# A change to a kernel

A Trainium2 kernel in Tile. Each change is traced through the code before it is run; then its result is given, and at the end why.

## The inputs

From the reference program:

~~~python
D_MODEL = 1024
BATCH = 1
SEQ = 512
DEPTH = 2
GRID_W = 64
CTX_LEN = 256
N_MIXERS = 3
N_HEADS = 16
N_KV_HEADS = 4
HEAD_DIM = 64
Q_PER_KV = N_HEADS // N_KV_HEADS
WINDOW = 128
ATTN_BLOCK = 128
ATTN_SCALE = HEAD_DIM ** -0.5
ROPE_BASE = 10000.0
ROPE_FREQS = HEAD_DIM // 4
CHUNK = 128
GMLP_WIDTH = D_MODEL
GMLP_GROUPS = 8
GMLP_GROUP_DIM = GMLP_WIDTH // GMLP_GROUPS
CONV_WIDTH = 3
N_EXPERTS = 16
N_EXPERT_GROUPS = 4
EXPERTS_PER_GROUP = N_EXPERTS // N_EXPERT_GROUPS
TOP_K = 2
D_EXPERT = 512
MOE_BLOCK = 128
ALPHA = (2 * DEPTH) ** 0.25
BETA = (8 * DEPTH) ** -0.25
LN_EPS = 1e-5
kernel_name = "hybrid_dit_interleaved_moe"
_drawn_inputs = setup_inputs
def setup_inputs(seed: int = 0) -> dict:
    key = jax.random.key(seed)
    keys = jax.random.split(key, 32)
    kgen = (keys[i] for i in range(32))
    D = D_MODEL
    def nrm(shape, scale):
        return jax.random.normal(next(kgen), shape, jnp.float32) * scale
    n_a = len(range(0, DEPTH, N_MIXERS))
    n_b = len(range(1, DEPTH, N_MIXERS))
    n_c = len(range(2, DEPTH, N_MIXERS))
    qkv_width = (N_HEADS + 2 * N_KV_HEADS) * HEAD_DIM
    return {
        "x": nrm((BATCH, SEQ, D), 1.0),
        "c": nrm((BATCH, D), 1.0),
        "ctx": nrm((BATCH, CTX_LEN, D), 1.0),
        "c_ctx": nrm((D,), 1.0),
        "w_mod": nrm((DEPTH, D, 6 * D), 0.5 * D ** -0.5),
        "b_mod": nrm((DEPTH, 6 * D), 0.02),
        "ln1_g": 1.0 + nrm((DEPTH, D), 0.02),
        "ln1_b": nrm((DEPTH, D), 0.02),
        "ln2_g": 1.0 + nrm((DEPTH, D), 0.02),
        "ln2_b": nrm((DEPTH, D), 0.02),
        "router_w": nrm((D, N_EXPERTS), D ** -0.5),
        "router_bias": nrm((N_EXPERTS,), 0.01),
        "moe_w1": nrm((DEPTH, N_EXPERTS, D, D_EXPERT), D ** -0.5),
        "moe_w3": nrm((DEPTH, N_EXPERTS, D, D_EXPERT), D ** -0.5),
        "moe_w2": nrm((DEPTH, N_EXPERTS, D_EXPERT, D), BETA * D_EXPERT ** -0.5),
        "a_w_qkv": nrm((n_a, D, qkv_width), D ** -0.5),
        "a_w_o": nrm((n_a, N_HEADS * HEAD_DIM, D), BETA * (N_HEADS * HEAD_DIM) ** -0.5),
        "a_sink": nrm((n_a, N_HEADS), 0.5),
        "b_w_in": nrm((n_b, D, 2 * GMLP_WIDTH), D ** -0.5),
        "b_b_in": nrm((n_b, 2 * GMLP_WIDTH), 0.02),
        "b_ln_g": 1.0 + nrm((n_b, GMLP_WIDTH), 0.02),
        "b_ln_b": nrm((n_b, GMLP_WIDTH), 0.02),
        "b_w_s": nrm((n_b, GMLP_GROUPS, CHUNK, CHUNK), 0.5 * CHUNK ** -0.5),
        "b_b_s": 1.0 + nrm((n_b, CHUNK, GMLP_GROUPS), 0.02),
        "b_w_out": nrm((n_b, GMLP_WIDTH, D), BETA * GMLP_WIDTH ** -0.5),
        "c_w_in": nrm((n_c, D, 3 * D), D ** -0.5),
        "c_w_conv": nrm((n_c, CONV_WIDTH, D), CONV_WIDTH ** -0.5),
        "c_w_out": nrm((n_c, D, D), BETA * D ** -0.5),
    }
def setup_inputs(seed=0):
    import zlib
    import numpy as np
    out = dict(_drawn_inputs(seed))
    spreads = {}
    factors = {'ctx': 5.907,
     'b_mod': 3.123,
     'a_sink': 64.0,
     'b_b_in': 8.0,
     'b_ln_g': 64.0,
     'b_ln_b': 64.0,
     'b_b_s': 38.935,
     'router_bias': 2.708}
    for name, (base, spread) in spreads.items():
        noise = np.random.default_rng([zlib.crc32(name.encode()), seed]).standard_normal(out[name].shape)
        drawn = base * np.exp(spread * noise) if base else spread * noise
        out[name] = jnp.asarray(drawn.astype(out[name].dtype))
    for name, factor in factors.items():
        out[name] = (out[name] * factor).astype(out[name].dtype)
    return out
~~~

## The kernel

This version passes the check below. Parts that the changes do not touch are left out, as marked.

~~~python
import math
from contextlib import ExitStack
import concourse.bass as bass
import concourse.tile as tile
from concourse import mybir
from concourse._compat import with_exitstack
F32 = mybir.dt.float32
F32R = mybir.dt.float32r
BF = mybir.dt.bfloat16
I32 = mybir.dt.int32
AF = mybir.ActivationFunctionType
OP = mybir.AluOpType
AX = mybir.AxisListType
ALPHA = 4.0 ** 0.25
EPS = 1e-5
D = 1024
T = 512
NT = 4
E = 16
NEG = -1.0e30
OOB = 16384.0
NS, NP, NU = 28, 12, 8
C_ID, C_MP, C_MN, C_COS, C_SIN, C_IOTA, C_TRI, C_SEL, C_SELX, C_T16, C_PAIR, C_MISC = (
    0, 128, 256, 384, 640, 896, 1024, 1152, 1280, 1408, 1664, 1680)
C_END = 1712
def make_consts():
    import numpy as np
    a = np.zeros((128, C_END), np.float32)
    i = np.arange(128)
    a[:, C_ID:C_ID + 128] = np.eye(128)
    a[:, C_MP:C_MP + 128] = np.where(i[None, :] < i[:, None], NEG, 0.0)
    a[:, C_MN:C_MN + 128] = np.where(i[None, :] > i[:, None], NEG, 0.0)
    tok = np.arange(T)
    fr = np.power(np.float32(10000.0), -np.arange(16, dtype=np.float32) / np.float32(16))
    ar = (tok // 64).astype(np.float32)[:, None] * fr[None, :]
    ac = (tok % 64).astype(np.float32)[:, None] * fr[None, :]
    ang = np.concatenate([ar, ar, ac, ac], -1).astype(np.float32)
    cos, sin = np.cos(ang), np.sin(ang)
    sgn = np.tile(np.concatenate([-np.ones(16), np.ones(16)]), 2)[None, :]
    a[:, C_COS:C_COS + 256] = cos.reshape(4, 128, 64).transpose(1, 0, 2).reshape(128, 256)
    a[:, C_SIN:C_SIN + 256] = (sin * sgn).reshape(4, 128, 64).transpose(1, 0, 2).reshape(128, 256)
    a[:, C_IOTA:C_IOTA + 128] = i[None, :]
    a[:, C_TRI:C_TRI + 128] = (i[:, None] < i[None, :])
    a[:, C_SEL:C_SEL + 128] = (i % 32 == 0)[:, None]
    a[:, C_SELX:C_SELX + 128] = (i % 32 == 16)[:, None]
    j = np.arange(16)
    a[:, C_T16:C_T16 + 256] = (j[None, :] <= j[:, None]).astype(np.float32).reshape(1, 256)
    j = np.arange(4)
    a[:, C_PAIR:C_PAIR + 16] = (j[None, :] < j[:, None]).astype(np.float32).reshape(1, 16)
    a[:, C_MISC] = i
    a[:, C_MISC + 1:C_MISC + 5] = j[None, :]
    return a
@with_exitstack
def hybrid_kernel(ctx: ExitStack, tc: tile.TileContext, A, out, dbg=None, stop=None):
    nc = tc.nc
    dbg = dbg or {}
    V, SC, PE, GP, SP = nc.vector, nc.scalar, nc.tensor, nc.gpsimd, nc.sync
    cst = ctx.enter_context(tc.tile_pool(name="cst", bufs=1))
    S = ctx.enter_context(tc.tile_pool(name="s", bufs=NS))
    XP = ctx.enter_context(tc.tile_pool(name="xp", bufs=6))
    sm = ctx.enter_context(tc.tile_pool(name="sm", bufs=1))
    ps = ctx.enter_context(tc.tile_pool(name="ps", bufs=2, space=bass.MemoryType.PSUM))
    dr = ctx.enter_context(tc.tile_pool(name="dr", bufs=1, space=bass.MemoryType.DRAM))
    pass
    uid = [0]
    def nid():
        uid[0] += 1
        return uid[0]
    def slot(shape, dt=F32, nm="s"):
        return S.tile(shape, dt, name=f"{nm}{nid()}", tag="s")
    def xslot(shape, dt=F32, nm="x"):
        return XP.tile(shape, dt, name=f"{nm}{nid()}", tag="x")
    def pslot():
        return PP[0].tile([128, 640], F32, name=f"P{nid()}", tag="P")
    def hslot(shape, dt=F32, nm="h"):
        return PP[0].tile(shape, dt, name=f"{nm}{nid()}", tag="h")
    def uslot(shape, dt=F32, nm="u"):
        return PP[0].tile(shape, dt, name=f"{nm}{nid()}", tag="u")
    def psA():
        return ps.tile([128, 1024], F32, name=f"pa{nid()}", tag="A", bufs=2)
    def psB():
        return ps.tile([128, 512], F32, name=f"pb{nid()}", tag="B", bufs=2)
    def psT(dt=F32):
        return ps.tile([128, 512], dt, name=f"pt{nid()}", tag="T", bufs=2)
    def small(shape, dt=F32, nm="m", bufs=2):
        return sm.tile(shape, dt, name=f"{nm}_{nid()}", tag=nm, bufs=bufs)
    def tt2(shape, dt=F32, nm="t"):
        return sm.tile(shape, dt, name=f"{nm}_{nid()}", tag="t2", bufs=9)
# ... lines 89 to 96 left out
    def moe_pieces(l):
        r = []
        for e in range(E):
            r += [("moe", l, e, j) for j in range(8)]
            if e:
                r += [("moe", l, e - 1, j) for j in range(8, 12)]
        return r + [("moe", l, E - 1, j) for j in range(8, 12)]
# ... lines 104 to 108 left out
    KSPLIT = ("qkv", "wo", "moe", "winv", "winu", "wout")
    raws, pairs = {}, {}
    issued, nsplit = [0], [0]
    LS, LR = [4], [8]
    limit = [pos["moe", 0, E - 1, 11] + 1]
    def issue(n):
        while issued[0] < min(n, limit[0]):
            p = pieces[issued[0]]
            src = A[p[0]]
            for q in p[1:]:
                src = src[q]
            t = slot([128, 1024], F32, "raw")
            SP.dma_start(t, src)
            raws[p] = t
            issued[0] += 1
    def split(src):
        hi = slot([128, 1024], F32R, "wh")
        lo = slot([128, 1024], F32R, "wl")
        SC.copy(hi, src)
        V.tensor_sub(lo, src, hi.bitcast(F32))
        return hi, lo
    def ensure_split(n):
        while nsplit[0] < min(n, limit[0]):
            p = pieces[nsplit[0]]
            if p[0] not in KSPLIT:
                if nsplit[0] not in used:
                    return
            else:
                issue(nsplit[0] + 1)
                pairs[p] = split(raws[p])
            nsplit[0] += 1
    used = set()
    def raw(*p):
        i = pos[p]
        used.add(i)
        issue(i + 1)
        return raws[p]
    def hl(*p):
        ensure_split(pos[p] + 1)
        return pairs[p]
    def adv(*p):
        i = pos[p]
        issue(i + 1 + LR[0])
        ensure_split(i + 1 + LS[0])
        issue(i + 1 + LS[0] + LR[0])
    cc = cst.tile([128, C_END], F32, name="cc")
    SC.dma_start(cc, A["consts"])
    cvec = cst.tile([128, 16], F32, name="cvec")
    SC.dma_start(cvec, A["cvec"])
    bcol = cst.tile([128, 2, 32], F32, name="bcol")
    SC.dma_start(bcol, A["bcol"])
    sinkv = cst.tile([128, 16], F32, name="sinkv")
    SC.dma_start(sinkv, A["sink"].to_broadcast([128, 16]))
    rb = cst.tile([128, 16], F32, name="rb")
    SC.dma_start(rb, A["rbias"].to_broadcast([128, 16]))
    rw = cst.tile([128, 8, 16], F32, name="rw")
    SC.dma_start(rw, A["rw"])
    binu = cst.tile([128, 8], F32, name="binu")
    SC.dma_start(binu, A["binu"])
    lncol = cst.tile([128, 2, 4, 8], F32, name="lncol")
    SC.dma_start(lncol, A["lncol"])
    onesf = cst.tile([128, 128], F32, name="onesf")
    GP.memset(onesf, 1.0)
    idf = cc[:, C_ID:C_ID + 128]
    cs = cst.tile([128, 8, 32], F32, name="cs")
    SC.activation(cs[:, :, 0:16], cvec[:, 0:8, None].to_broadcast([128, 8, 16]), AF.Silu)
    SC.activation(cs[:, :, 16:32], cvec[:, 8:16, None].to_broadcast([128, 8, 16]), AF.Silu)
    sel2 = cst.tile([128, 2], F32R, name="sel2")
    V.tensor_copy(sel2[:, 0:1], cc[:, C_SEL:C_SEL + 1])
    V.tensor_copy(sel2[:, 1:2], cc[:, C_SELX:C_SELX + 1])
    idr = cst.tile([128, 128], F32R, name="idr")
    V.tensor_copy(idr, idf)
    idb = cst.tile([128, 128], BF, name="idb")
    V.tensor_copy(idb, idf)
    mk = cst.tile([128, 2, 128], BF, name="mk")
    V.tensor_copy(mk.rearrange("p a b -> p (a b)"), cc[:, C_MP:C_MP + 256])
    iotab = cst.tile([128, 128], BF, name="iotab")
    V.tensor_copy(iotab, cc[:, C_IOTA:C_IOTA + 128])
    trib = cst.tile([128, 128], BF, name="trib")
    V.tensor_copy(trib, cc[:, C_TRI:C_TRI + 128])
    onesb = cst.tile([128, 128], BF, name="onesb")
    V.memset(onesb, 1.0)
    selr = cst.tile([128, 128], F32R, name="selr")
    V.tensor_copy(selr, cc[:, C_SEL:C_SEL + 128])
    nsink = cst.tile([128, 16], F32, name="nsink")
    V.tensor_scalar(nsink, sinkv, -1.0, None, op0=OP.mult)
    mdr = dr.tile([8, D], F32, name="mdr")
    hdr = dr.tile([T, D], F32, name="hdr")
    zdr = [dr.tile([T, D], F32, name=f"zdr{l}") for l in range(2)]
    mcol = [cst.tile([128, 32, 2], F32, name=f"mcol{l}") for l in range(2)]
    gacc = {}
    def gemv(l, j):
        w = raw("mod", l, j)
        if j % 4 == 0:
            gacc[l] = psB()
        p = gacc[l]
        c0 = (j // 2 % 2) * 256
        for k in range(4):
            PE.matmul(p[32 * k:32 * k + 32, c0:c0 + 256], cs[:, (j % 2) * 4 + k, :], w[:, k * 256:(k + 1) * 256],
                      start=(j % 2 == 0), stop=(j % 2 == 1), skip_group_check=True)
        adv("mod", l, j)
        if j % 4 < 3:
            return
        n = j // 4
        ph = tt2([128, 512], F32R, "gph")
        pl = tt2([128, 512], F32R, "gpl")
        SC.copy(ph, p)
        V.tensor_sub(pl, p, ph.bitcast(F32))
        if n in (0, 1, 2, 3, 6, 7, 8, 9):
            q = psT()
            for c in range(4):
                PE.matmul(q[:, 2 * c:2 * c + 2], ph[:, c * 128:(c + 1) * 128], sel2, start=(c == 0), stop=False,
                          skip_group_check=True)
                PE.matmul(q[:, 2 * c:2 * c + 2], pl[:, c * 128:(c + 1) * 128], sel2, start=False, stop=True,
                          skip_group_check=True)
            c0 = (n if n < 4 else n - 2) * 4
            m = mcol[l][:, c0:c0 + 4, :]
            V.tensor_tensor(m, q[:, 0:8].rearrange("p (c t) -> p c t", t=2),
                            bcol[:, l, c0:c0 + 4, None].to_broadcast([128, 4, 2]), op=OP.add)
            if n in (2, 3, 8, 9):
                V.tensor_scalar(m, m, 1.0, None, op0=OP.add)
        if n >= 4:
            q = psT()
            PE.matmul(q, selr, ph, start=True, stop=False)
            PE.matmul(q, selr, pl, start=False, stop=True)
            bm = tt2([1, 512], F32, "gb")
            SC.dma_start(bm, A["bmod"][l:l + 1, n * 512:(n + 1) * 512])
            r = tt2([1, 512], F32, "gr")
            V.tensor_add(r, q[0:1, :], bm)
            row = l * 4 + (n - 4) // 2
            SC.dma_start(mdr[row:row + 1, (n % 2) * 512:(n % 2) * 512 + 512], r)
    def load_row(ap, nm="row", alloc=slot):
        t = alloc([128, D], F32, nm)
        SC.dma_start(t, ap.to_broadcast([128, D]))
        return t
    LS[0], LR[0] = 4, 14
    for j in range(16):
        gemv(0, j)
    dump("mcol", mcol[0][:, 0:16].rearrange("p a b -> p (a b)"))
    def hsplit(src, hi, lo, k, col, n):
        g, b = mcol[0][:, 8 + k, col:col + 1], mcol[0][:, k, col:col + 1]
        tmp = tt2([128, 512], F32, "ht")[:, :n]
        V.tensor_scalar(tmp, src, g, b, op0=OP.mult, op1=OP.add)
        SC.activation(hi, src, AF.Identity, bias=b, scale=g)
        V.tensor_sub(lo, tmp, hi.bitcast(F32))
    cT, hT = {}, {}
    att = ExitStack()
    PP = [att.enter_context(tc.tile_pool(name="ph", bufs=8))]
# ... lines 257 to 272 left out
    def proj(p, h, i, w, c):
        r = slice(i * 128, (i + 1) * 128)
        for j in range(4):
            wh, wl = hl(w, 4 * c + j)
            for kk in range(2):
                k = 2 * j + kk
                hh, hlo = h[k]
                o = slice(kk * 512, kk * 512 + 512)
                PE.matmul(p, hh[:, r], wh[:, o], start=(k == 0), stop=False)
                PE.matmul(p, hh[:, r], wl[:, o], start=False, stop=False)
                PE.matmul(p, hlo[:, r], wh[:, o], start=False, stop=(k == 7))
# ... lines 284 to 304 left out
    def flush():
        while todo:
            todo.pop(0)()
# ... lines 308 to 321 left out
        V.tensor_tensor(kl, kv_, kh.bitcast(F32), op=OP.subtract)
        def tail():
            for s, src in ((0, kh), (1, kl)):
                pt = psT(F32R)
                for g in range(4):
                    PE.transpose(pt[:, g * 128:(g + 1) * 128], src[:, g].rearrange("p a d -> p (a d)"), idr)
                pv = pt.bitcast(F32).rearrange("p (g n) -> p g n", g=4)
                cp = SC.copy if s == 0 else V.tensor_copy
                if i < 4:
                    for b in range(2):
                        cp(kT[s][b][:, :, i * 128:(i + 1) * 128], pv[:, 2 * b:2 * b + 2])
                else:
                    cp(kTc[s][:, :, (i - 4) * 128:(i - 3) * 128], pv)
# ... lines 335 to 339 left out
    def gem(n):
        for _ in range(n):
            if nmod[0] < 96:
                gemv(nmod[0] // 48, nmod[0] % 48)
                nmod[0] += 1
# ... lines 345 to 356 left out
        def tail():
            for s in range(2):
                pt = psT(F32R)
                for h in range(4):
                    PE.transpose(pt[:, h * 128:(h + 1) * 128], qbs[s][:, h].rearrange("p a d -> p (a d)"), idr)
                (SC.copy if s == 0 else V.tensor_copy)(qT[c, t][:, s * 4:s * 4 + 4, :],
                                                       pt.bitcast(F32).rearrange("p (g n) -> p g n", g=4))
# ... lines 364 to 372 left out
    OT = {}
    LR[0] = 6
    def att_unit(t, p, prev):
# ... lines 376 to 379 left out
        P = {}
# ... lines 381 to 412 left out
        for _ in pv:
            pass
        return P, list(range(lo, hi)) + [4, 5]
    def att_pv(t, p, P, kbs):
# ... lines 417 to 419 left out
        for i, kb in enumerate(kbs):
            tl = slot([128, 2, 512], F32, "PT")
            for a in range(2):
# ... lines 423 to 426 left out
                if a == 0:
                    yield
            def mm(i=i, kb=kb, tl=tl):
                for a in range(2):
                    g = 2 * p + a
                    PE.matmul(po[a * 64:(a + 1) * 64, :], Vt[kb // 3][:, kb % 3, g * 64:(g + 1) * 64], tl[:, a, :],
                              start=(i == 0), stop=(i == nb - 1), skip_group_check=True)
# ... lines 434 to 442 left out
    PP[0] = att.enter_context(tc.tile_pool(name="pp", bufs=NP))
# ... lines 444 to 449 left out
    for _ in att_pv(*prev):
# ... lines 451 to 455 left out
    PP[0] = ctx.enter_context(tc.tile_pool(name="pu", bufs=NU))
    def ln_stats(z, w):
# ... lines 458 to 462 left out
        v = small([128, 3], F32, w + "nv")
        V.tensor_scalar(v[:, 0:1], mv[:, 1:2], EPS, None, op0=OP.add)
        y = small([128, 1], F32, w + "ny")
        yi = y.bitcast(I32)
        V.tensor_scalar(yi, v[:, 0:1].bitcast(I32), 1, None, op0=OP.arith_shift_right)
        V.tensor_scalar(yi, yi, -1, 0x5F3759DF, op0=OP.mult, op1=OP.add)
        V.tensor_scalar(v[:, 1:2], v[:, 0:1], 0.25, None, op0=OP.mult)
        V.tensor_scalar(v[:, 2:3], v[:, 0:1], 0.0625, None, op0=OP.mult)
        u = small([128, 1], F32, w + "nu")
        for i in range(3):
            V.scalar_tensor_tensor(u, y, v[:, i:i + 1], y, op0=OP.mult, op1=OP.mult)
            V.scalar_tensor_tensor(y, u, -3.0, y, op0=OP.add, op1=OP.mult)
        V.tensor_scalar(y, y, -0.125, None, op0=OP.mult)
        nmr = small([128, 1], F32, w + "nm")
        V.scalar_tensor_tensor(nmr, mv[:, 0:1], -1.0, y, op0=OP.mult, op1=OP.mult)
        return y, nmr
    RT = {}
    def ln1_rows(l):
        ga = load_row(mdr[l * 4:l * 4 + 1, :], alloc=uslot)
        G = load_row(mdr[l * 4 + 2:l * 4 + 3, :], alloc=uslot)
        B = load_row(mdr[l * 4 + 1:l * 4 + 2, :], alloc=uslot)
        g1 = load_row(A["ln1_g"][l:l + 1, :], alloc=uslot)
        b1 = load_row(A["ln1_b"][l:l + 1, :], alloc=uslot)
        t = uslot([128, D], F32, "row")
        GP.tensor_mul(t, G, b1)
        GP.tensor_add(B, B, t)
        GP.tensor_add(B, B, b1)
        V.scalar_tensor_tensor(G, G, 1.0, g1, op0=OP.add, op1=OP.mult)
        SC.mul(g1, g1, ALPHA)
        SC.mul(b1, b1, ALPHA)
# ... lines 493 to 497 left out
        rwg = small([128, 8, 16], F32, "rwg", 1)
        V.tensor_tensor(rwg, rw, gc[:, :, None].to_broadcast([128, 8, 16]), op=OP.mult)
        p = psT()
        for k in range(8):
            PE.matmul(p[:, 0:16], onesf, rwg[:, k, :], start=(k == 0), stop=(k == 7))
        q = psT()
        for k in range(8):
            PE.matmul(q[:, 0:16], bc[:, k:k + 1].to_broadcast([128, 128]), rw[:, k, :], start=(k == 0), stop=(k == 7))
        R = {}
        R["rwg"] = rwg
        R["se"] = small([128, 16], F32, "Rse", 1)
        R["be"] = small([128, 16], F32, "Rbe", 1)
        V.tensor_copy(R["se"], p[:, 0:16])
        V.tensor_copy(R["be"], q[:, 0:16])
        R["sel"] = small([128, 4, 16], BF, "Rsel", 1)
        R["aux"] = small([128, 4, 16, 8], BF, "Raux", 1)
        R["key"] = small([128, 4, 16], F32, "Rkey", 1)
        R["gi"] = small([128, 16], I32, "Rgi", 1)
        R["g"] = small([128, 16], F32, "Rg", 1)
        GP.tensor_copy(R["aux"][:, :, :, 0], cc[:, C_MISC:C_MISC + 1, None].to_broadcast([128, 4, 16]))
        GP.tensor_copy(R["aux"][:, :, :, 1], cc[:, C_MISC + 1:C_MISC + 5, None].to_broadcast([128, 4, 16]))
        GP.memset(R["aux"][:, :, :, 2], 1.0)
        GP.memset(R["aux"][:, :, :, 6:8], 0.0)
        RT[l] = R
        return ga, g1, b1, G, B
    def out_half(name, n, lh, z, x, ga, t, p):
        for j in range(4):
            wh, wl = hl(name, 4 * n + j)
            for i in range(2):
                c = j * 2 + i
                o = slice(i * 512, i * 512 + 512)
                PE.matmul(p, lh(t, c, 0), wh[:, o], start=(c == 0), stop=False)
                PE.matmul(p, lh(t, c, 0), wl[:, o], start=False, stop=False)
                PE.matmul(p, lh(t, c, 1), wh[:, o], start=False, stop=(c == 7))
        ns = slice(n * 512, n * 512 + 512)
        V.tensor_mul(z[:, ns], p, ga[:, ns])
        V.scalar_tensor_tensor(z[:, ns], x[:, ns], ALPHA, z[:, ns], op0=OP.mult, op1=OP.add)
    def logits(l, z, n, lg):
        pt = psT()
        for k in range(4):
            PE.transpose(pt[:, k * 128:(k + 1) * 128], z[:, n * 512 + k * 128:n * 512 + (k + 1) * 128], idf)
        zt = tt2([128, 512], F32, "zt")
        SC.copy(zt, pt)
        for k in range(4):
            PE.matmul(lg, zt[:, k * 128:(k + 1) * 128], RT[l]["rwg"][:, n * 4 + k, :], start=(n + k == 0),
                      stop=(n + k == 4), skip_group_check=True)
    def route(l, t, lg, rstd, nmr):
        R = RT[l]
        pair = cc[:, C_PAIR:C_PAIR + 16].rearrange("p (a b) -> p a b", a=4)
        u = small([128, 16], F32, "ru")
        V.scalar_tensor_tensor(u, R["se"], nmr, R["be"], op0=OP.mult, op1=OP.add)
        V.scalar_tensor_tensor(u, lg, rstd, u, op0=OP.mult, op1=OP.add)
        s = small([128, 16], F32, "rs")
        SC.activation(s, u, AF.Sigmoid)
# ... lines 552 to 554 left out
        eq = small([128, 4, 4, 4], F32, "req")
        sj = ss[:, :, None, :].to_broadcast([128, 4, 4, 4])
        si = ss[:, :, :, None].to_broadcast([128, 4, 4, 4])
        V.tensor_tensor(gt, sj, si, op=OP.is_gt)
        V.tensor_tensor(eq, sj, si, op=OP.is_equal)
        V.tensor_tensor(eq, eq, pair[:, None, :, :].to_broadcast([128, 4, 4, 4]), op=OP.mult)
        V.tensor_add(gt, gt, eq)
        rank = small([128, 4, 4], F32, "rrk")
        V.tensor_reduce(rank, gt, axis=AX.X, op=OP.add)
        sel = small([128, 4, 4], F32, "rse")
        w2 = small([128, 4, 4], F32, "rw2")
        V.scalar_tensor_tensor(w2, rank, 1.5, ss, op0=OP.is_lt, op1=OP.mult)
        gs = small([128, 4], F32, "rgs")
        V.tensor_reduce(gs, w2, axis=AX.X, op=OP.add)
        gg = small([128, 4, 4], F32, "rgg")
        ge = small([128, 4, 4], F32, "rge")
        gj = gs[:, None, :].to_broadcast([128, 4, 4])
        gi = gs[:, :, None].to_broadcast([128, 4, 4])
        V.tensor_tensor(gg, gj, gi, op=OP.is_gt)
        V.tensor_tensor(ge, gj, gi, op=OP.is_equal)
        V.tensor_mul(ge, ge, pair)
        V.tensor_add(gg, gg, ge)
        rg = small([128, 4], F32, "rrg")
        V.tensor_reduce(rg, gg, axis=AX.X, op=OP.add)
        win = small([128, 4], F32, "rwn")
        V.tensor_scalar(win, rg, 0.5, None, op0=OP.is_lt)
        V.scalar_tensor_tensor(sel, rank, 1.5, win[:, :, None].to_broadcast([128, 4, 4]), op0=OP.is_lt, op1=OP.mult)
        sel16 = sel.rearrange("p a b -> p (a b)")
        V.tensor_copy(R["sel"][:, t, :], sel16)
        pp = psB()[:, :16]
        PE.matmul(pp, trib, R["sel"][:, t, :], start=True, stop=(t == 0))
        for a in range(t):
            PE.matmul(pp, onesb, R["sel"][:, a, :], start=False, stop=(a == t - 1))
        g = small([128, 16], F32, "rg")
        den = small([128, 1], F32, "rdn")
        V.scalar_tensor_tensor(g, s, 1.0, sel16, op0=OP.mult, op1=OP.mult, accum_out=den)
        V.reciprocal(den, den)
        V.tensor_scalar(g, g, den, None, op0=OP.mult)
        for i in range(3):
            V.tensor_copy(R["aux"][:, t, :, 3 + i], g)
            if i < 2:
                V.tensor_sub(g, g, R["aux"][:, t, :, 3 + i])
        V.scalar_tensor_tensor(R["key"][:, t, :], pp, 1.0, sel16, op0=OP.add, op1=OP.mult)
        V.tensor_scalar(R["key"][:, t, :], R["key"][:, t, :], -1.0, None, op0=OP.add)
    def slot_index(r, n, gi, g):
        ix = small([128, 6], F32, "six")[:, :n]
        iv = small([128, 6], F32, "siv")[:, :n]
        V.scalar_tensor_tensor(ix, r[:, :, 1], 128.0, r[:, :, 0], op0=OP.mult, op1=OP.add)
        V.tensor_scalar(iv, r[:, :, 2], -OOB, OOB, op0=OP.mult, op1=OP.add)
        V.tensor_add(gi, ix, iv)
        V.tensor_add(g, r[:, :, 3], r[:, :, 4])
        V.tensor_add(g, g, r[:, :, 5])
    def slots(l, e0, e1):
        R = RT[l]
        n = e1 - e0
        p = psB()
        for i in range(n):
            for t in range(4):
                oh = small([128, 128], BF, "oh", 6)
                V.tensor_scalar(oh, iotab, R["key"][:, t, e0 + i:e0 + i + 1], None, op0=OP.is_equal)
                PE.matmul(p[:, i * 8:i * 8 + 8], oh, R["aux"][:, t, e0 + i, :], start=(i == 0 and t == 0),
                          stop=(t == 3), skip_group_check=True)
        r = small([128, 6, 8], F32, "sr")[:, :n]
        V.tensor_copy(r.rearrange("p a b -> p (a b)"), p[:, :n * 8])
        slot_index(r, n, R["gi"][:, e0:e1], R["g"][:, e0:e1])
    def gather(gi):
        xg = uslot([128, D], F32, "xg")
        GP.memset(xg, 0.0)
        GP.indirect_dma_start(out=xg, out_offset=None, in_=hdr,
                              in_offset=bass.IndirectOffsetOnAxis(ap=gi, axis=0),
                              bounds_check=T - 1, oob_is_err=False)
        return xg
    def to_xT(xg):
        xt = [uslot([128, 8, 128], F32R, "xt") for _ in range(2)]
        for a in range(2):
            pt = psT()
            for k in range(4):
                c = (a * 4 + k) * 128
                PE.transpose(pt[:, k * 128:(k + 1) * 128], xg[:, c:c + 128], idf)
            d = slice(a * 4, a * 4 + 4)
            pv = pt.rearrange("p (k n) -> p k n", k=4)
            SC.copy(xt[0][:, d, :], pv)
            V.tensor_sub(xt[1][:, d, :], pv, xt[0][:, d, :].bitcast(F32))
        return xt
    def gemm1(xt, get, adv):
        p = psA()
        for k in range(8):
            w = get(k)
            for a, b in ((0, 0), (0, 1), (1, 0)):
                for n in range(2):
                    ns = slice(n * 512, n * 512 + 512)
                    PE.matmul(p[:, ns], xt[a][:, k, :], w[b][:, ns], start=(k == 0 and a + b == 0),
                              stop=(k == 7 and a == 1))
            adv(k)
        return p
    def glu(p):
        s = tt2([128, 512], F32, "si")
        SC.activation(s, p[:, :512], AF.Silu)
        V.tensor_mul(s, s, p[:, 512:])
        return s
    def to_hT(s):
        pt = psT()
        for k in range(4):
            PE.transpose(pt[:, k * 128:(k + 1) * 128], s[:, k * 128:(k + 1) * 128], idf)
        hh = tt2([128, 512], F32R, "hh")
        hlo = tt2([128, 512], F32R, "hl")
        SC.copy(hh, pt)
        V.tensor_sub(hlo, pt, hh.bitcast(F32))
        return hh, hlo
    def scatter(l, py, g, gi, gf):
        ys = uslot([128, D], F32, "ys")
        for n in range(2):
            ns = slice(n * 512, n * 512 + 512)
            V.scalar_tensor_tensor(ys[:, ns], py[n], g, gf[:, ns], op0=OP.mult, op1=OP.mult)
        GP.indirect_dma_start(out=zdr[l], out_offset=bass.IndirectOffsetOnAxis(ap=gi, axis=0), in_=ys,
                              in_offset=None, bounds_check=T - 1, oob_is_err=False, compute_op=OP.add)
    def gemm2(ht, get, adv):
        py = [psB(), psB()]
        for k in range(4):
            w = get(8 + k)
            for a, b in ((0, 0), (0, 1), (1, 0)):
                for n in range(2):
                    PE.matmul(py[n], ht[a][:, k * 128:(k + 1) * 128], w[b][:, n * 512:n * 512 + 512],
                              start=(k == 0 and a + b == 0), stop=(k == 3 and a == 1))
            adv(8 + k)
        return py
    def moe(l):
        R = RT[l]
        gf = load_row(mdr[l * 4 + 3:l * 4 + 4, :], alloc=xslot)
        slots(l, 0, 1)
        xg = gather(R["gi"][:, 0:1])
        slots(l, 1, 4)
        for a in range(1, 4):
            slots(l, 4 * a, 4 * a + 4)
        xt = to_xT(xg)
        overflow_plan(l)
        pend = None
        LS[0], LR[0] = 6, 8
        def fin():
            e, ht = pend
            py = gemm2(ht, lambda j: hl("moe", l, e, j), lambda j: adv("moe", l, e, j))
            scatter(l, py, R["g"][:, e:e + 1], R["gi"][:, e:e + 1], gf)
        for e in range(E):
            if e + 1 < E:
                xg = gather(R["gi"][:, e + 1:e + 2])
            p = gemm1(xt, lambda j: hl("moe", l, e, j), lambda j: adv("moe", l, e, j))
            s = glu(p)
            if e + 1 < E:
                xt = to_xT(xg)
            if pend:
                fin()
            pend = (e, to_hT(s))
        fin()
        overflow(l, gf)
        limit[0] = len(pieces)
    def overflow_plan(l):
        R = RT[l]
        pp = psB()[:, :16]
        for t in range(4):
            PE.matmul(pp, onesb, R["sel"][:, t, :], start=(t == 0), stop=(t == 3))
        ov = small([128, 16], F32, "oov", 1)
        t1 = small([128, 16], F32, "ot1", 1)
        V.tensor_scalar(ov, pp, 128.5, None, op0=OP.is_gt)
        for lim in (256.5, 384.5):
            V.tensor_scalar(t1, pp, lim, None, op0=OP.is_gt)
            V.tensor_add(ov, ov, t1)
        cum = small([128, 16], F32, "ocum", 1)
        q = tt2([128, 16, 16], F32, "oq")
        V.tensor_tensor(q, cc[:, C_T16:C_T16 + 256].rearrange("p (a b) -> p a b", a=16),
                        ov[:, None, :].to_broadcast([128, 16, 16]), op=OP.mult)
        V.tensor_reduce(cum, q, axis=AX.X, op=OP.add)
        iota7 = cc[:, C_IOTA:C_IOTA + 7]
        L = tt2([128, 7, 16], F32, "oL")
        V.tensor_tensor(L, cum[:, None, :].to_broadcast([128, 7, 16]), iota7[:, :, None].to_broadcast([128, 7, 16]),
                        op=OP.is_le)
        eb = small([128, 8], F32, "oeb", 1)
        jb = small([128, 8], F32, "ojb", 1)
        V.tensor_reduce(eb[:, 0:7], L, axis=AX.X, op=OP.add)
        V.tensor_scalar(eb[:, 0:7], eb[:, 0:7], 15.0, None, op0=OP.min)
        V.tensor_tensor(L, L, ov[:, None, :].to_broadcast([128, 7, 16]), op=OP.mult)
        V.tensor_reduce(jb[:, 0:7], L, axis=AX.X, op=OP.add)
        V.tensor_sub(jb[:, 0:7], iota7, jb[:, 0:7])
        V.tensor_scalar(jb[:, 0:7], jb[:, 0:7], 1.0, -128.0, op0=OP.add, op1=OP.mult)
        ints = small([128, 8], I32, "oint", 1)
        V.tensor_copy(ints[:, 0:7], eb[:, 0:7])
        V.tensor_copy(ints[:, 7:8], cum[:, 15:16])
        R["eb"], R["jb"], R["int"] = eb, jb, ints
    def overflow(l, gf):
        R = RT[l]
        why = "blocks past the first of an expert: their count and experts are bounded by the number of tokens"
        n = nc.values_load(R["int"][0:1, 7:8], min_val=0, max_val=7, skip_runtime_bounds_check_because=why)
        wr = {}
        def fetch(b):
            ew = nc.values_load(R["int"][0:1, b:b + 1], engines=[mybir.EngineType.SP], min_val=0, max_val=E - 1,
                                skip_runtime_bounds_check_because=why)
            for j in range(12):
                wr[b, j] = slot([128, 1024], F32, "raw")
                SP.dma_start(wr[b, j], A["moe"][l, bass.ds(ew, 1), j].rearrange("a p n -> (a p) n"), cond=n > b)
        def block(b):
            e1 = small([128, 16], F32, "oe1", 1)
            V.tensor_scalar(e1, cc[:, C_IOTA:C_IOTA + 16], R["eb"][:, b:b + 1], None, op0=OP.is_equal)
            q = tt2([128, 4, 16], F32, "obq")
            V.tensor_tensor(q, R["key"], e1[:, None, :].to_broadcast([128, 4, 16]), op=OP.mult)
            kb = small([128, 4], F32, "okb", 1)
            V.tensor_reduce(kb, q, axis=AX.X, op=OP.add)
            V.tensor_scalar(kb, kb, R["jb"][:, b:b + 1], None, op0=OP.add)
            ab = small([128, 4, 8], BF, "oab", 1)
            for t in range(4):
                q8 = tt2([128, 8, 16], F32, "oq8")
                V.tensor_tensor(q8, R["aux"][:, t].rearrange("p e c -> p c e"),
                                e1[:, None, :].to_broadcast([128, 8, 16]), op=OP.mult)
                a8 = small([128, 8], F32, "oa8")
                V.tensor_reduce(a8, q8, axis=AX.X, op=OP.add)
                V.tensor_copy(ab[:, t, :], a8)
            p = psB()
            for t in range(4):
                oh = small([128, 128], BF, "oh", 6)
                V.tensor_scalar(oh, iotab, kb[:, t:t + 1], None, op0=OP.is_equal)
                PE.matmul(p[:, 0:8], oh, ab[:, t, :], start=(t == 0), stop=(t == 3))
            r = small([128, 1, 8], F32, "osr", 1)
            V.tensor_copy(r.rearrange("p a b -> p (a b)"), p[:, :8])
            gi = small([128, 1], I32, "ogi", 1)
            g = small([128, 1], F32, "og", 1)
            slot_index(r, 1, gi, g)
            xg = gather(gi)
            xt = uslot([128, 8, 128], F32, "xt")
            for a in range(2):
                pt = psT()
                for k in range(4):
                    c = (a * 4 + k) * 128
                    PE.transpose(pt[:, k * 128:(k + 1) * 128], xg[:, c:c + 128], idf)
                (SC.copy if a else V.tensor_copy)(xt[:, a * 4:a * 4 + 4, :], pt.rearrange("p (k n) -> p k n", k=4))
            p = psA()
            for k in range(8):
                for i in range(2):
                    ns = slice(i * 512, i * 512 + 512)
                    PE.matmul(p[:, ns], xt[:, k, :], wr[b, k][:, ns], start=(k == 0), stop=(k == 7))
            s = glu(p)
            pt = psT()
            for k in range(4):
                PE.transpose(pt[:, k * 128:(k + 1) * 128], s[:, k * 128:(k + 1) * 128], idf)
            ht = tt2([128, 512], F32, "hh")
            SC.copy(ht, pt)
            py = [psB(), psB()]
            for k in range(4):
                for i in range(2):
                    PE.matmul(py[i], ht[:, k * 128:(k + 1) * 128], wr[b, 8 + k][:, i * 512:i * 512 + 512],
                              start=(k == 0), stop=(k == 3))
            scatter(l, py, g, gi, gf)
        fetch(0)
        for b in range(7):
            if b < 6:
                fetch(b + 1)
            with tc.If(n > b):
                block(b)
    def mix_out(l, name, X, lh):
        ga, g1, b1, G, B = ln1_rows(l)
        for j in range(8):
# ... lines 813 to 815 left out
        for t in range(4):
            z = xslot([128, D], F32, "z")
            p = psA()
            for n in range(2):
                out_half(name, n, lh, z, X[t], ga, t, p[:, n * 512:(n + 1) * 512])
            lg = psB()[:, :16]
            for n in range(2):
                logits(l, z, n, lg)
            rstd, nmr = ln_stats(z, "a")
            route(l, t, lg, rstd, nmr)
            SC.activation(z, z, AF.Identity, bias=nmr, scale=rstd)
            h = uslot([128, D], F32, "h")
            V.tensor_mul(h, z, G)
            V.tensor_add(h, h, B)
# ... lines 830 to 834 left out
    X = [xslot([128, D], F32, "x") for _ in range(4)]
# ... lines 836 to 839 left out
    moe(0)
    g2 = load_row(A["ln2_g"][0:1, :], alloc=uslot)
    b2 = load_row(A["ln2_b"][0:1, :], alloc=uslot)
    binv = load_row(A["binv"], alloc=uslot)
    lng = load_row(A["blng"], alloc=uslot)
    lnb = load_row(A["blnb"], alloc=uslot)
    gc = small([128, 8], F32, "gc2", 1)
    bc = small([128, 8], F32, "bc2", 1)
# ... lines 848 to 851 left out
    X = []
    gk = {k: (gT[k // 2][0][:, k % 2, :], gT[k // 2][1][:, k % 2, :]) for k in range(8)}
    vv = [slot([128, D], F32, "v") for t in range(4)]
    def pre(t):
        x = xslot([128, D], F32, "x")
        SP.dma_start(x, zdr[0][t * 128:(t + 1) * 128, :])
        rstd, nmr = ln_stats(x, "b")
        SC.activation(x, x, AF.Identity, bias=nmr, scale=rstd)
# ... lines 860 to 879 left out
    def vhalf(t, n):
        ns = slice(n * 512, n * 512 + 512)
        p = psB()
        proj(p, gk, t, "winv", n)
        v = vv[t][:, ns]
        V.tensor_add(v, p, binv[:, ns])
        SC.activation(v, v, AF.Gelu_apprx_tanh)
    def vnorm(t):
        v = vv[t]
        rstd, nmr = ln_stats(v, "c")
        SC.activation(v, v, AF.Identity, bias=nmr, scale=rstd)
        V.tensor_mul(v, v, lng)
        V.tensor_add(v, v, lnb)
# ... lines 893 to 919 left out
        SC.activation(uT, p, AF.Gelu_apprx_tanh, bias=binu[:, f:f + 1])
# ... lines 921 to 941 left out
        SC.activation(x, x, AF.Identity, bias=nmr, scale=rstd)
# ... lines 943 to 987 left out
def kernel(**inputs):
    import concourse.bacc as _bacc
    from concourse.bass_utils import run_bass_kernel_spmd as _run
    nc = _bacc.Bacc("TRN2", target_bir_lowering=False, num_devices=1)
    arrays = host_arrays(inputs)
    A = {k: nc.dram_tensor("in_" + k, a.shape, mybir.dt.from_np(a.dtype), kind="ExternalInput").ap()
         for k, a in arrays.items()}
    out = nc.dram_tensor("out_x", (1, T, D), F32, kind="ExternalOutput").ap()
    with tile.TileContext(nc) as tc:
        hybrid_kernel(tc, A, out)
    r = _run(nc, [{"in_" + k: a for k, a in arrays.items()}], core_ids=[0])
    return r.results[0]["out_x"]
~~~

## The check

Each version is built for the chip and then run in the instruction-level simulator with its race detector on. The run must end, and the outputs must be finite and agree with the reference within bounds. A version can fail by a data race, a semaphore race, a deadlock, NaN or inf, wrong values, a read of memory that it has not written, or a refusal by the build. The simulator fills memory that was never written with NaN and refuses most reads of bytes that still belong to an earlier tile. Tile gives a tile its slot at its first write; tiles of one tag take their slots in the order in which the code first writes them, while other ready work may be reordered; a deadlock over slots is found when the kernel is built.

## Change 1, to the kernel above

~~~diff
--- before.py
+++ after.py
@@ -20,9 +20,8 @@
 NEG = -1.0e30
 OOB = 16384.0
 NS, NP, NU = 28, 12, 8
-C_ID, C_MP, C_MN, C_COS, C_SIN, C_IOTA, C_TRI, C_SEL, C_SELX, C_T16, C_PAIR, C_MISC = (
-    0, 128, 256, 384, 640, 896, 1024, 1152, 1280, 1408, 1664, 1680)
-C_END = 1712
+C_ID, C_COS, C_SIN, C_T16, C_PAIR, C_MISC, C_KEEP = 0, 128, 384, 640, 896, 912, 944
+C_MP, C_MN, C_IOTA, C_TRI, C_SEL, C_SELX, C_END = 944, 1072, 1200, 1328, 1456, 1584, 1712
 def make_consts():
     import numpy as np
     a = np.zeros((128, C_END), np.float32)
@@ -49,6 +48,7 @@
     a[:, C_PAIR:C_PAIR + 16] = (j[None, :] < j[:, None]).astype(np.float32).reshape(1, 16)
     a[:, C_MISC] = i
     a[:, C_MISC + 1:C_MISC + 5] = j[None, :]
+    a[:, C_MISC + 8:C_MISC + 24] = np.arange(16)[None, :]
     return a
 @with_exitstack
 def hybrid_kernel(ctx: ExitStack, tc: tile.TileContext, A, out, dbg=None, stop=None):
@@ -151,8 +151,10 @@
         issue(i + 1 + LR[0])
         ensure_split(i + 1 + LS[0])
         issue(i + 1 + LS[0] + LR[0])
-    cc = cst.tile([128, C_END], F32, name="cc")
-    SC.dma_start(cc, A["consts"])
+    cc = cst.tile([128, C_KEEP], F32, name="cc")
+    SC.dma_start(cc, A["consts"][:, :C_KEEP])
+    ct = xslot([128, 1024], F32, "ct")
+    SC.dma_start(ct[:, :C_END - C_KEEP], A["consts"][:, C_KEEP:])
     cvec = cst.tile([128, 16], F32, name="cvec")
     SC.dma_start(cvec, A["cvec"])
     bcol = cst.tile([128, 2, 32], F32, name="bcol")
@@ -174,22 +176,22 @@
     SC.activation(cs[:, :, 0:16], cvec[:, 0:8, None].to_broadcast([128, 8, 16]), AF.Silu)
     SC.activation(cs[:, :, 16:32], cvec[:, 8:16, None].to_broadcast([128, 8, 16]), AF.Silu)
     sel2 = cst.tile([128, 2], F32R, name="sel2")
-    V.tensor_copy(sel2[:, 0:1], cc[:, C_SEL:C_SEL + 1])
-    V.tensor_copy(sel2[:, 1:2], cc[:, C_SELX:C_SELX + 1])
+    V.tensor_copy(sel2[:, 0:1], ct[:, C_SEL - C_KEEP:C_SEL - C_KEEP + 1])
+    V.tensor_copy(sel2[:, 1:2], ct[:, C_SELX - C_KEEP:C_SELX - C_KEEP + 1])
     idr = cst.tile([128, 128], F32R, name="idr")
     V.tensor_copy(idr, idf)
     idb = cst.tile([128, 128], BF, name="idb")
     V.tensor_copy(idb, idf)
     mk = cst.tile([128, 2, 128], BF, name="mk")
-    V.tensor_copy(mk.rearrange("p a b -> p (a b)"), cc[:, C_MP:C_MP + 256])
+    V.tensor_copy(mk.rearrange("p a b -> p (a b)"), ct[:, C_MP - C_KEEP:C_MP - C_KEEP + 256])
     iotab = cst.tile([128, 128], BF, name="iotab")
-    V.tensor_copy(iotab, cc[:, C_IOTA:C_IOTA + 128])
+    V.tensor_copy(iotab, ct[:, C_IOTA - C_KEEP:C_IOTA - C_KEEP + 128])
     trib = cst.tile([128, 128], BF, name="trib")
-    V.tensor_copy(trib, cc[:, C_TRI:C_TRI + 128])
+    V.tensor_copy(trib, ct[:, C_TRI - C_KEEP:C_TRI - C_KEEP + 128])
     onesb = cst.tile([128, 128], BF, name="onesb")
     V.memset(onesb, 1.0)
     selr = cst.tile([128, 128], F32R, name="selr")
-    V.tensor_copy(selr, cc[:, C_SEL:C_SEL + 128])
+    V.tensor_copy(selr, ct[:, C_SEL - C_KEEP:C_SEL - C_KEEP + 128])
     nsink = cst.tile([128, 16], F32, name="nsink")
     V.tensor_scalar(nsink, sinkv, -1.0, None, op0=OP.mult)
     mdr = dr.tile([8, D], F32, name="mdr")
@@ -512,6 +514,7 @@
         R["sel"] = small([128, 4, 16], BF, "Rsel", 1)
         R["aux"] = small([128, 4, 16, 8], BF, "Raux", 1)
         R["key"] = small([128, 4, 16], F32, "Rkey", 1)
+        R["gw"] = small([128, 4, 16], F32, "Rgw", 1)
         R["gi"] = small([128, 16], I32, "Rgi", 1)
         R["g"] = small([128, 16], F32, "Rg", 1)
         GP.tensor_copy(R["aux"][:, :, :, 0], cc[:, C_MISC:C_MISC + 1, None].to_broadcast([128, 4, 16]))
@@ -590,6 +593,7 @@
         V.scalar_tensor_tensor(g, s, 1.0, sel16, op0=OP.mult, op1=OP.mult, accum_out=den)
         V.reciprocal(den, den)
         V.tensor_scalar(g, g, den, None, op0=OP.mult)
+        V.tensor_copy(R["gw"][:, t, :], g)
         for i in range(3):
             V.tensor_copy(R["aux"][:, t, :, 3 + i], g)
             if i < 2:
@@ -597,8 +601,8 @@
         V.scalar_tensor_tensor(R["key"][:, t, :], pp, 1.0, sel16, op0=OP.add, op1=OP.mult)
         V.tensor_scalar(R["key"][:, t, :], R["key"][:, t, :], -1.0, None, op0=OP.add)
     def slot_index(r, n, gi, g):
-        ix = small([128, 6], F32, "six")[:, :n]
-        iv = small([128, 6], F32, "siv")[:, :n]
+        ix = small([128, 8], F32, "six")[:, :n]
+        iv = small([128, 8], F32, "siv")[:, :n]
         V.scalar_tensor_tensor(ix, r[:, :, 1], 128.0, r[:, :, 0], op0=OP.mult, op1=OP.add)
         V.tensor_scalar(iv, r[:, :, 2], -OOB, OOB, op0=OP.mult, op1=OP.add)
         V.tensor_add(gi, ix, iv)
@@ -617,8 +621,9 @@
         r = small([128, 6, 8], F32, "sr")[:, :n]
         V.tensor_copy(r.rearrange("p a b -> p (a b)"), p[:, :n * 8])
         slot_index(r, n, R["gi"][:, e0:e1], R["g"][:, e0:e1])
-    def gather(gi):
-        xg = uslot([128, D], F32, "xg")
+    def gather(gi, xg=None):
+        if xg is None:
+            xg = uslot([128, D], F32, "xg")
         GP.memset(xg, 0.0)
         GP.indirect_dma_start(out=xg, out_offset=None, in_=hdr,
                               in_offset=bass.IndirectOffsetOnAxis(ap=gi, axis=0),
@@ -687,7 +692,6 @@
         for a in range(1, 4):
             slots(l, 4 * a, 4 * a + 4)
         xt = to_xT(xg)
-        overflow_plan(l)
         pend = None
         LS[0], LR[0] = 6, 8
         def fin():
@@ -701,6 +705,8 @@
             s = glu(p)
             if e + 1 < E:
                 xt = to_xT(xg)
+            if e == 1:
+                overflow_plan(l)
             if pend:
                 fin()
             pend = (e, to_hT(s))
@@ -723,7 +729,7 @@
         V.tensor_tensor(q, cc[:, C_T16:C_T16 + 256].rearrange("p (a b) -> p a b", a=16),
                         ov[:, None, :].to_broadcast([128, 16, 16]), op=OP.mult)
         V.tensor_reduce(cum, q, axis=AX.X, op=OP.add)
-        iota7 = cc[:, C_IOTA:C_IOTA + 7]
+        iota7 = cc[:, C_MISC + 8:C_MISC + 15]
         L = tt2([128, 7, 16], F32, "oL")
         V.tensor_tensor(L, cum[:, None, :].to_broadcast([128, 7, 16]), iota7[:, :, None].to_broadcast([128, 7, 16]),
                         op=OP.is_le)
@@ -735,15 +741,44 @@
         V.tensor_reduce(jb[:, 0:7], L, axis=AX.X, op=OP.add)
         V.tensor_sub(jb[:, 0:7], iota7, jb[:, 0:7])
         V.tensor_scalar(jb[:, 0:7], jb[:, 0:7], 1.0, -128.0, op0=OP.add, op1=OP.mult)
-        ints = small([128, 8], I32, "oint", 1)
-        V.tensor_copy(ints[:, 0:7], eb[:, 0:7])
-        V.tensor_copy(ints[:, 7:8], cum[:, 15:16])
-        R["eb"], R["jb"], R["int"] = eb, jb, ints
+        R["int"] = small([128, 8], I32, "oint", 1)
+        V.tensor_copy(R["int"][:, 0:7], eb[:, 0:7])
+        V.tensor_copy(R["int"][:, 7:8], cum[:, 15:16])
+        V.tensor_tensor(L, cc[:, None, C_MISC + 8:C_MISC + 24].to_broadcast([128, 7, 16]),
+                        eb[:, 0:7, None].to_broadcast([128, 7, 16]), op=OP.is_equal)
+        Lb = L[:, None, :, :].to_broadcast([128, 4, 7, 16])
+        kb = small([128, 4, 7], F32, "okb", 1)
+        gb = small([128, 4, 7], F32, "ogb", 1)
+        for dst, src in ((kb, R["key"]), (gb, R["gw"])):
+            q = tt2([128, 4, 7, 16], F32, "obq")
+            V.tensor_tensor(q, src[:, :, None, :].to_broadcast([128, 4, 7, 16]), Lb, op=OP.mult)
+            V.tensor_reduce(dst, q, axis=AX.X, op=OP.add)
+        V.tensor_tensor(kb, kb, jb[:, None, 0:7].to_broadcast([128, 4, 7]), op=OP.add)
+        ab = small([128, 4, 7, 8], BF, "oab", 1)
+        V.tensor_copy(ab[:, :, :, 0:3], R["aux"][:, :, 0:7, 0:3])
+        V.memset(ab[:, :, :, 6:8], 0.0)
+        for i in range(3):
+            V.tensor_copy(ab[:, :, :, 3 + i], gb)
+            if i < 2:
+                V.tensor_sub(gb, gb, ab[:, :, :, 3 + i])
+        p = psT()
+        for b in range(7):
+            for t in range(4):
+                oh = small([128, 128], BF, "oh", 6)
+                V.tensor_scalar(oh, iotab, kb[:, t, b:b + 1], None, op0=OP.is_equal)
+                PE.matmul(p[:, b * 8:b * 8 + 8], oh, ab[:, t, b, :], start=(b == 0 and t == 0), stop=(t == 3),
+                          skip_group_check=True)
+        r = small([128, 7, 8], F32, "osr", 1)
+        V.tensor_copy(r.rearrange("p a b -> p (a b)"), p[:, :56])
+        R["ogi"] = small([128, 7], I32, "ogi", 1)
+        R["og"] = small([128, 7], F32, "og", 1)
+        slot_index(r, 7, R["ogi"], R["og"])
     def overflow(l, gf):
         R = RT[l]
         why = "blocks past the first of an expert: their count and experts are bounded by the number of tokens"
         n = nc.values_load(R["int"][0:1, 7:8], min_val=0, max_val=7, skip_runtime_bounds_check_because=why)
         wr = {}
+        xgs = [uslot([128, D], F32, "xo") for _ in range(2)]
         def fetch(b):
             ew = nc.values_load(R["int"][0:1, b:b + 1], engines=[mybir.EngineType.SP], min_val=0, max_val=E - 1,
                                 skip_runtime_bounds_check_because=why)
@@ -751,32 +786,7 @@
                 wr[b, j] = slot([128, 1024], F32, "raw")
                 SP.dma_start(wr[b, j], A["moe"][l, bass.ds(ew, 1), j].rearrange("a p n -> (a p) n"), cond=n > b)
         def block(b):
-            e1 = small([128, 16], F32, "oe1", 1)
-            V.tensor_scalar(e1, cc[:, C_IOTA:C_IOTA + 16], R["eb"][:, b:b + 1], None, op0=OP.is_equal)
-            q = tt2([128, 4, 16], F32, "obq")
-            V.tensor_tensor(q, R["key"], e1[:, None, :].to_broadcast([128, 4, 16]), op=OP.mult)
-            kb = small([128, 4], F32, "okb", 1)
-            V.tensor_reduce(kb, q, axis=AX.X, op=OP.add)
-            V.tensor_scalar(kb, kb, R["jb"][:, b:b + 1], None, op0=OP.add)
-            ab = small([128, 4, 8], BF, "oab", 1)
-            for t in range(4):
-                q8 = tt2([128, 8, 16], F32, "oq8")
-                V.tensor_tensor(q8, R["aux"][:, t].rearrange("p e c -> p c e"),
-                                e1[:, None, :].to_broadcast([128, 8, 16]), op=OP.mult)
-                a8 = small([128, 8], F32, "oa8")
-                V.tensor_reduce(a8, q8, axis=AX.X, op=OP.add)
-                V.tensor_copy(ab[:, t, :], a8)
-            p = psB()
-            for t in range(4):
-                oh = small([128, 128], BF, "oh", 6)
-                V.tensor_scalar(oh, iotab, kb[:, t:t + 1], None, op0=OP.is_equal)
-                PE.matmul(p[:, 0:8], oh, ab[:, t, :], start=(t == 0), stop=(t == 3))
-            r = small([128, 1, 8], F32, "osr", 1)
-            V.tensor_copy(r.rearrange("p a b -> p (a b)"), p[:, :8])
-            gi = small([128, 1], I32, "ogi", 1)
-            g = small([128, 1], F32, "og", 1)
-            slot_index(r, 1, gi, g)
-            xg = gather(gi)
+            xg = xgs[b % 2]
             xt = uslot([128, 8, 128], F32, "xt")
             for a in range(2):
                 pt = psT()
@@ -784,6 +794,8 @@
                     c = (a * 4 + k) * 128
                     PE.transpose(pt[:, k * 128:(k + 1) * 128], xg[:, c:c + 128], idf)
                 (SC.copy if a else V.tensor_copy)(xt[:, a * 4:a * 4 + 4, :], pt.rearrange("p (k n) -> p k n", k=4))
+            if b < 6:
+                gather(R["ogi"][:, b + 1:b + 2], xgs[1 - b % 2])
             p = psA()
             for k in range(8):
                 for i in range(2):
@@ -800,7 +812,8 @@
                 for i in range(2):
                     PE.matmul(py[i], ht[:, k * 128:(k + 1) * 128], wr[b, 8 + k][:, i * 512:i * 512 + 512],
                               start=(k == 0), stop=(k == 3))
-            scatter(l, py, g, gi, gf)
+            scatter(l, py, R["og"][:, b:b + 1], R["ogi"][:, b:b + 1], gf)
+        gather(R["ogi"][:, 0:1], xgs[0])
         fetch(0)
         for b in range(7):
             if b < 6:
~~~

### Trace

1. Hunks in order.
 - Constants re-laid: kept group 0..944, transient group 944..1712; `C_MISC+8..+24` gains 0..15.
 - `cc` shrinks to 944 columns; `ct`, tag "x", takes the other 768.
 - Setup copies read `ct` at `- C_KEEP`.
 - `R["gw"]` [128,4,16] is added and filled in `route`.
 - `six`/`siv` widen to 8; `gather` takes an optional tile.
 - `overflow_plan` moves into the expert loop at `e == 1`, between `to_xT` and `fin`, and computes the indices of all seven blocks (psT, tag t2, small tags okb, ogb, oab, osr, ogi, og).
 - `overflow` holds two "u" tiles, prefetches block 0 outside the If and block b+1 inside block b.

2. Do the columns tile without overlap? 0+128=128; 128+256=384; 384+256=640; 640+256=896; 896+16=912; 912+32=944. Transient: 944, 1072, 1200, 1328, 1456, 1584, end 1712. In MISC: column 912 is i, 913..916 are 0..3, 920..935 are 0..15; none overlap. `C_MP` and `C_MN` remain adjacent, so the 256-wide `mk` copy reads both. No collision.

3. Does any printed reader of `cc` reach past 944? `idf`, `C_PAIR`, `C_T16`, `C_MISC` all end at or before 944. The former `C_IOTA` uses outside the setup copies became `C_MISC + 8`. In `ct`, the highest read is 640+1, below the 768 columns written. `C_SEL - C_KEEP` is 512, end 640. Unprinted readers in rope are not settled here; cosine and sine columns are in the kept part.

4. Can `ct` hold an "x" slot too long? Its last printed reader is the `selr` copy during setup. Six slots exist; it is written before later "x" tiles, and its readers depend only on the DMA. The slot returns without needing any later tile.

5. Who writes `gw` before it is read? `V.tensor_copy(R["gw"][:, t, :], g)` runs after `g` is divided by `den` and before the residual loop overwrites `g`. t=0..3 fill all 64 columns. The plan runs after all four routes. Closed by that position.

6. Tag pressure at the new place, e=1. t2 has 9 slots of 512 floats. Live: `hh`,`hl` of expert 0 and `si` of expert 1. The plan adds `oq` (256), `L` (112), two `obq` (4*7*16=448). That is seven at most, and each plan tile ends without waiting for a later t2 tile. psB: `pp` comes before `py` of `fin`, and is released by the DVE comparisons. psT: `p` follows the two tiles of `to_xT` and precedes that of `to_hT`; its end is the `osr` copy. No circular wait is formed.

7. Is the one-hot right? After `jb` is reduced, `L` is overwritten by `is_equal` of 0..15 with `eb[:, b]`. `eb` is no longer modified then. `q = src * Lb` has free dims 4,7,16: key strides 16,0,1 and L strides 0,16,1. Partition plus three free dims is the shape that `route` uses in `eq`. Reducing over X gives [4,7], matching `kb` and `gb`.

8. Are values equal to the removed block's? Old: `kb` = selected key + `jb[b]`; new: the same, `jb` broadcast over t. Old `ab` came from `aux` of the chosen expert. New columns 0:3 come from experts 0..6: column 0 is i, column 1 is t, column 2 is 1 for every expert, so taking expert b's copy instead of the selected expert's changes nothing. Columns 3..5 are a three-way bf16 split of the selected gate, the same split as in `route`. Columns 6:8 are set to zero, so all eight are written before the matmul.

9. PSUM groups: 28 matmuls into one bank, columns b*8. `start` only at b=0,t=0. The PSUM page of the Trainium skill says the first flag clears bits of the whole bank, and a later matmul overwrites where the bit is clear. b=1,t=0 therefore overwrites columns 8..15, t=1..3 add. b=6 ends at 56, and the copy reads exactly 56.

10. Blocks b ≥ n are now computed as well. There all `L` entries are 1, so `eb`=min(16,15)=15 and `jb`=-(b-n+1)*128. Keys of expert 15 may match a window, or none. Any index is finite, and unmatched rows give 16384, skipped by `bounds_check`. The scatter is still inside `If(n > b)`, so no such block adds. With n=0 the unconditional `gather` of column 0 reaches only `xgs[0]`; that tile's readers sit under the If.

11. Slot index widths: `[:, :n]` with n=7 needs seven columns; `six`/`siv` now have eight. `ogi` is int32 [128,7]; `ogi[:, b:b+1]` is a one-column slice like `gi[:, e:e+1]`. The ordinary `slots` calls use n of at most 4.

12. Prefetch by hand. Before the loop: `gather(ogi 0, xgs[0])`. Block 0: transposes read `xgs[0]`, then memset and gather of `ogi 1` into `xgs[1]`. Block 1: transposes read `xgs[1]`, then `xgs[0]` is refilled with `ogi 2`. Block 5: reads `xgs[1]`, fills `xgs[0]` with `ogi 6`. Block 6: reads `xgs[0]`, no gather. Reaching block b means n > b, hence n > b-1, so the filling block ran. Bytes read are always written.

13. Is the refill in block 1 ordered after block 0's transposes, and is a read ordered after a gather in an earlier If? These are accesses of the same tiles, which Tile tracks and gives semaphores. Cross-If dependence also exists through `zdr`, written by every block's scatter. `xgs[1]` gets its slot inside the first If and stays live into later ones; the Trainium skill does not say anything against or about that, so it stays the least certain point.

14. Tag "u": eight slots. Overflow holds `xo` twice, plus `xt` and `ys` per block. First writes run `xgs[0]`, `xt`, `xgs[1]`, `ys`, then `xt`, `ys` again. Block 0's `xt` ends at its gemm, `ys` at its scatter. Neither waits on an `xo` release, so two held slots leave room.

15. Space and engines: `cc` gives back 3072 bytes; the added small tiles are around 1.2 KiB, less `oe1` and `oa8`. GpSimd touches only SBUF and DRAM in `gather`; Vector reads `p` from PSUM as a single PSUM input. The removed psB use leaves no waiter behind.

16. Removed `R["eb"]`, `R["jb"]`: no printed reader is left; `block` uses `og` and `ogi` only. `fetch` still reads `R["int"]`, whose values are unchanged. The second layer's bufs=1 tiles `oint`, `ogi` and `og` wait for the first layer's overflow, which precedes them in code.

17. No fault follows from the printed lines. The riskiest access is the read of `xgs[b % 2]` filled in an earlier If; `if b < 6: gather(R["ogi"][:, b + 1:b + 2], xgs[1 - b % 2])` under n > b closes who writes it, and tile tracking its order. The forecast is a pass, with some doubt over the tile living across If blocks and over left-out readers of moved columns.

Verdict before the run: it passes the check (chance of passing: 80 in 100).

### Result

The version passed the check.

## Why change 1 passed

A near version was refused by the build:

~~~text
ValueError: Not enough space for pool "ph" with 32 kb per partition, max_allocated=0 in MemoryType.SB. There was 31.65625 kb per partition left
  Pool allocated at kernel.py:256
  line 1008, in kernel: hybrid_kernel(tc, A, out)
~~~

From that version to this one (the hunks that bear on the fault; 5 others are left out):

~~~diff
--- before.py
+++ after.py
@@ -21,7 +21,6 @@
 OOB = 16384.0
 NS, NP, NU = 28, 12, 8
-C_ID, C_MP, C_MN, C_COS, C_SIN, C_IOTA, C_TRI, C_SEL, C_SELX, C_T16, C_PAIR, C_MISC = (
-    0, 128, 256, 384, 640, 896, 1024, 1152, 1280, 1408, 1664, 1680)
-C_END = 1712
+C_ID, C_COS, C_SIN, C_T16, C_PAIR, C_MISC, C_KEEP = 0, 128, 384, 640, 896, 912, 944
+C_MP, C_MN, C_IOTA, C_TRI, C_SEL, C_SELX, C_END = 944, 1072, 1200, 1328, 1456, 1584, 1712
 def make_consts():
     import numpy as np
@@ -152,6 +152,8 @@
         ensure_split(i + 1 + LS[0])
         issue(i + 1 + LS[0] + LR[0])
-    cc = cst.tile([128, C_END], F32, name="cc")
-    SC.dma_start(cc, A["consts"])
+    cc = cst.tile([128, C_KEEP], F32, name="cc")
+    SC.dma_start(cc, A["consts"][:, :C_KEEP])
+    ct = xslot([128, 1024], F32, "ct")
+    SC.dma_start(ct[:, :C_END - C_KEEP], A["consts"][:, C_KEEP:])
     cvec = cst.tile([128, 16], F32, name="cvec")
     SC.dma_start(cvec, A["cvec"])
~~~

The risk was SBUF space. A pool's space is the sum over its tags of the largest tile's bytes per partition times the tag's slots. By the near version's message, pool "ph" needed 32 KiB and found 31.65625 KiB, a shortfall of 352 bytes.

That version still held all 1712 columns of `cc` (6848 bytes) for the whole kernel. The passing version has `cc = cst.tile([128, C_KEEP], F32, name="cc")`: 944 columns, 3776 bytes, so 3072 bytes come back. Setup-only columns go to `ct = xslot([128, 1024], F32, "ct")`, which takes one of six existing 4096-byte slots and adds none. By this arithmetic 34.65625 KiB would be left (not run).

The squeeze most likely came from the small tiles. With sizes rounded to 32 bytes, `Rgw` adds 256, `okb` 96, `ogb` 128, `oab` 384 and `osr` 192; `oe1` and `oa8` give back 64 each. The net is 928 bytes, against 3072 returned, so the change shrinks the total by 2144. The original kernel fitted, so this one does. The deciding rule is the message's; the sizes are the code's. The build refusal gave no program to run.

On a chip. No chip run of this version is shown, and a pass in the simulator leaves that open.

The trace in hindsight. The forecast was right. Step 15 decided the real risk: "`cc` gives back 3072 bytes" is 768 columns of 4 bytes, and it exceeds the growth. Its "around 1.2 KiB" is the full unrounded size of the new and enlarged tiles other than `six` and `siv`, 1208 bytes; part of that existed before, and rounded to 32 the net growth is 928. The step did not see that without the give-back the build stops, and step 17 named the tile living across If blocks as riskiest instead. The pass settles that doubt for the simulator only, on the paths that this run took, and the doubt over left-out readers of moved columns, which step 3 left open. Steps 2 to 5 and 7 to 14 hold on recounting. In step 6 the clause "each plan tile ends without waiting for a later t2 tile" is false: `L` is read by the two multiplies that write the later `obq` tiles, so it ends only after both have their slots. Its count of seven in nine slots still holds, so no circular wait follows.

To carry over. When new long-lived tiles are added to a kernel near its SBUF limit, add up bytes per partition times slots for what grows and what shrinks in the pools that are open together, since a net decrease there keeps a fit that the growth alone would break.
